# A change to a kernel

A Trainium2 kernel in Tile. Each change is traced through the code before it is run; then its result is given, and at the end why.

## The inputs

From the reference program:

~~~python
D_MODEL = 1024
BATCH = 1
SEQ = 512
DEPTH = 1
DEC_BATCH = 8
DEC_SEQ = 8
PAST_LEN = 2048
PAGE_SIZE = 128
BRANCH_W = D_MODEL // 2
N_BRANCH = 3
RET_HEADS = 4
RET_DV = BRANCH_W // RET_HEADS
RET_DK = RET_DV // 2
RET_W = RET_HEADS * RET_DV
RET_CHUNK = 128
ATT_HEADS = 8
ATT_KV_HEADS = 2
ATT_DH = BRANCH_W // ATT_HEADS
WINDOW = 128
CONV_DIM = BRANCH_W
CONV_W = 3
D_FF = 4 * D_MODEL
D_PLE = 256
EPS = 1e-6
IN_SPLITS = (RET_HEADS * RET_DK, RET_HEADS * RET_DK, RET_W, RET_W,
             ATT_HEADS * ATT_DH, ATT_KV_HEADS * ATT_DH, ATT_KV_HEADS * ATT_DH,
             CONV_DIM, CONV_DIM, CONV_DIM, N_BRANCH * D_MODEL)
N_IN = sum(IN_SPLITS)
kernel_name = 'hybrid_retention_swa_shortconv_decoder_step'
_drawn_inputs = setup_inputs
def setup_inputs(seed: int = 0) -> dict:
    key = jax.random.key(seed)
    ks = jax.random.split(key, 24)
    f32 = jnp.float32
    win = min(WINDOW, PAST_LEN)
    def nrm(k, shape, scale):
        return jax.random.normal(k, shape, f32) * scale
    def gain(k):
        return 1.0 + 0.05 * jax.random.normal(k, (DEPTH, D_MODEL), f32)
    return {
        'x_prompt': nrm(ks[0], (BATCH, SEQ, D_MODEL), 1.0),
        'x_sample': nrm(ks[1], (DEC_BATCH, DEC_SEQ, D_MODEL), 1.0),
        'p_prompt': nrm(ks[2], (DEPTH, BATCH, SEQ, D_PLE), 1.0),
        'p_sample': nrm(ks[3], (DEPTH, DEC_BATCH, DEC_SEQ, D_PLE), 1.0),
        'state_ret': nrm(ks[4], (DEPTH, DEC_BATCH, RET_HEADS, RET_DK, RET_DV), 1.0),
        'cache_win_k': nrm(ks[5], (DEPTH, DEC_BATCH, win, ATT_KV_HEADS, ATT_DH), 1.0),
        'cache_win_v': nrm(ks[6], (DEPTH, DEC_BATCH, win, ATT_KV_HEADS, ATT_DH), 1.0),
        'state_conv': nrm(ks[7], (DEPTH, DEC_BATCH, CONV_W - 1, CONV_DIM), 1.0),
        'g_mix_pre': gain(ks[8]),
        'w_in': nrm(ks[9], (DEPTH, D_MODEL, N_IN), D_MODEL ** -0.5),
        'conv_w': nrm(ks[10], (DEPTH, CONV_W, CONV_DIM), CONV_W ** -0.5),
        'attn_sinks': nrm(ks[11], (DEPTH, ATT_HEADS), 0.5),
        'w_branch': nrm(ks[12], (DEPTH, N_BRANCH, BRANCH_W, D_MODEL), BRANCH_W ** -0.5),
        'w_out': nrm(ks[13], (DEPTH, D_MODEL, D_MODEL), D_MODEL ** -0.5),
        'g_mix_post': gain(ks[14]),
        'g_ffn_pre': gain(ks[15]),
        'w_ff1': nrm(ks[16], (DEPTH, D_MODEL, D_FF), D_MODEL ** -0.5),
        'w_ff2': nrm(ks[17], (DEPTH, D_FF, D_MODEL), D_FF ** -0.5),
        'g_ffn_post': gain(ks[18]),
        'g_ple': gain(ks[19]),
        'w_ple_gate': nrm(ks[20], (DEPTH, D_MODEL, D_MODEL), D_MODEL ** -0.5),
        'w_ple_proj': nrm(ks[21], (DEPTH, D_PLE, D_MODEL), D_PLE ** -0.5),
    }
def setup_inputs(seed=0):
    import zlib
    import numpy as np
    out = dict(_drawn_inputs(seed))
    spreads = {}
    factors = {'attn_sinks': 4.232, 'g_ple': 23.482}
    for name, (base, spread) in spreads.items():
        noise = np.random.default_rng([zlib.crc32(name.encode()), seed]).standard_normal(out[name].shape)
        drawn = base * np.exp(spread * noise) if base else spread * noise
        out[name] = __import__('jax').numpy.asarray(drawn.astype(out[name].dtype))
    for name, factor in factors.items():
        out[name] = (out[name] * factor).astype(out[name].dtype)
    return out
~~~

## The kernel

This version passes the check below.

~~~python
from contextlib import ExitStack
import concourse.bass as bass
import concourse.tile as tile
from concourse import bass_utils, mybir
from concourse._compat import with_exitstack
F32 = mybir.dt.float32
F32R = mybir.dt.float32r
AF = mybir.ActivationFunctionType
ALU = mybir.AluOpType
AX = mybir.AxisListType
P = 128
T = 576
H = 288
NP = 512
EPS = 1e-6
SLOPES = [2.0 ** (-(h + 1)) for h in range(8)]
C_IDENT, C_DMASK, C_QDEC, C_KDEC, C_CDEC, C_DMS, C_QDS, C_KDS, C_DIST, C_ATTS, C_END = (
    0, 128, 640, 1152, 1156, 1158, 1414, 1446, 1478, 1734, 2118)
S_G, S_CW, S_SC, S_SINK, S_SINKS, S_END = 0, 40, 52, 116, 124, 125
def panels():
    out = []
    def cols(name, ms):
        for m in ms:
            out.append([(name, k, m) for k in range(8)])
    cols("rq", range(2))
    cols("rk", range(2))
    cols("rv", range(4))
    cols("rg", range(4))
    for t in range(4):
        cols("cc", [t])
        cols("ch", [t])
        cols("cb", [t])
    for n in ("conv", "ret", "att"):
        if n == "ret":
            cols("ak", [0])
            cols("av", [0])
            cols("aq", range(4))
        for mp in range(4):
            cols("g" + n, [2 * mp])
            out.append([("b" + n, k, m) for m in (2 * mp, 2 * mp + 1) for k in range(4)])
            cols("g" + n, [2 * mp + 1])
    cols("wo", range(8))
    out.append([("pp", k, m) for m in range(4) for k in range(2)])
    for c in range(4):
        cols("f1", range(8 * c, 8 * c + 8))
        out.extend([[("f2", 8 * c + k, m) for k in range(8)] for m in range(8)])
    out.append([("pp", k, m) for m in range(4, 8) for k in range(2)])
    cols("pg", range(8))
    return out
@with_exitstack
def decoder_step(ctx: ExitStack, tc: tile.TileContext, xT, pT, W, consts, smalls, s0q, s0t, ckT, cv,
                 yT, o_rp, o_rs, o_akT, o_avT, o_ck, o_cv, o_conv):
    nc = tc.nc
    V, A, G, PE = nc.vector, nc.scalar, nc.gpsimd, nc.tensor
    cpool = ctx.enter_context(tc.tile_pool(name="cpool", bufs=1))
    big = ctx.enter_context(tc.tile_pool(name="big", bufs=14))
    wst = ctx.enter_context(tc.tile_pool(name="wst", bufs=2))
    whi = ctx.enter_context(tc.tile_pool(name="whi", bufs=3))
    wlo = ctx.enter_context(tc.tile_pool(name="wlo", bufs=3))
    tmp = ctx.enter_context(tc.tile_pool(name="tmp", bufs=5))
    hlf = ctx.enter_context(tc.tile_pool(name="hlf", bufs=3))
    bgt = ctx.enter_context(tc.tile_pool(name="bgt", bufs=5))
    sml = ctx.enter_context(tc.tile_pool(name="sml", bufs=4))
    psum = ctx.enter_context(tc.tile_pool(name="psum", bufs=8, space=bass.MemoryType.PSUM))
    uid = [0]
    def nm(s):
        uid[0] += 1
        return f"{s}{uid[0]}"
    def bigt(dt=F32, s="big"):
        return big.tile([P, 4, T], dt, tag="big", name=nm(s))
    def tmpt(dt=F32):
        return tmp.tile([P, T], dt, tag="tmp", name=nm("tmp"))
    def bgtile(dt=F32):
        return bgt.tile([P, 512], dt, tag="bgt", name=nm("bgt"))
    def bank(s="ps"):
        return psum.tile([P, 512], F32, tag="ps", name=nm(s))
    def halft():
        return hlf.tile([P, H], F32, tag="hlf", name=nm("hlf"))
    class Act8:
        def __init__(self, dt=F32, s="a8", n=2):
            self.t = [bigt(dt, s) for _ in range(n)]
        def __call__(self, k):
            return self.t[k // 4][:, k % 4, :]
    plan = panels()
    wprep = {}
    def prep(j, pieces=1):
        if j >= len(plan) or j in wprep:
            return
        st = wst.tile([P, 8, P], F32, tag="wst", name=nm("wst"))
        hi = whi.tile([P, 8, P], F32R, tag="whi", name=nm("whi"))
        lo = wlo.tile([P, 8, P], F32R, tag="wlo", name=nm("wlo"))
        wprep[j] = (hi, lo)
        n = 8 // pieces
        for q in range(pieces):
            c = slice(n * q, n * q + n)
            nc.sync.dma_start(out=st[:, c, :].rearrange("p k m -> p (k m)"), in_=W[j][:, n * P * q:n * P * q + n * P])
            A.copy(out=hi[:, c, :], in_=st[:, c, :])
            V.tensor_tensor(out=lo[:, c, :], in0=st[:, c, :], in1=hi[:, c, :].bitcast(F32), op=ALU.subtract)
            yield
    pos = [0]
    def need(j):
        for _ in prep(j):
            pass
    def nextw(ahead=2):
        j = pos[0]
        for q in range(j, j + ahead + 1):
            need(q)
        pos[0] += 1
        return wprep.pop(j)
    bg = []
    def pump(n=1):
        for _ in range(n):
            while bg:
                try:
                    next(bg[0])
                    break
                except StopIteration:
                    bg.pop(0)
    def drain():
        while bg:
            pump()
    HS = (slice(0, H), slice(H, T))
    def mm(w, kw, ps, xh, xl, first, last):
        hi, lo = w
        for lhs, rhs, s, e in ((hi, xh, first, False), (hi, xl, False, False), (lo, xh, False, last)):
            for i, p in enumerate(ps):
                if p is not None:
                    PE.matmul(p[:, :H], lhsT=lhs[:, kw, :], rhs=rhs[:, HS[i]], start=s, stop=e)
    def unit(w, xh, xl, kws, ks, half=None):
        ps = [bank("pm") if half in (None, i) else None for i in range(2)]
        n = len(ks)
        for q in range(n):
            mm(w, kws[q], ps, xh(ks[q]), xl(ks[q]), q == 0, q == n - 1)
            if q % 4 == 3:
                pump()
        return ps
    def kgroup(ws, xh, xl, half=None):
        ps = [[bank("pm") if half in (None, i) else None for i in range(2)] for _ in ws]
        for k in range(8):
            for w, p in zip(ws, ps):
                mm(w, k, p, xh(k), xl(k), k == 0, k == 7)
        return ps
    sm = cpool.tile([P, S_END], F32, name="sm")
    A.dma_start(out=sm, in_=smalls)
    X = Act8(F32, "x")
    cst = cpool.tile([P, C_END], F32, name="cst")
    ident = cst[:, C_IDENT:C_IDENT + P]
    ones_d = cpool.tile([P, P], F32, name="ones_d")
    V.memset(ones_d, 1.0 / 1024.0)
    ones_h = cpool.tile([P, P], F32, name="ones_h")
    V.memset(ones_h, 1.0 / 128.0)
    mhalf = cpool.tile([P, 18], F32, name="mhalf")
    V.memset(mhalf, -0.5)
    def gain(i, k):
        return sm[:, S_G + 8 * i + k:S_G + 8 * i + k + 1]
    def rsqrt(v, w, out, c=1.0):
        nb = w // 32
        t1 = tmpt()
        V.transpose(t1[:, :w], v)
        tv = t1[:, :w].rearrange("p (b q) -> p b q", q=32)
        a = sml.tile([P, 18], F32, tag="rs_a", name=nm("rs_a"))
        b = sml.tile([P, 18], F32, tag="rs_b", name=nm("rs_b"))
        d = sml.tile([P, 18], F32, tag="rs_d", name=nm("rs_d"))
        a, b, d = a[:, :nb], b[:, :nb], d[:, :nb]
        V.tensor_scalar(a, tv[:, :, 0], EPS, None, op0=ALU.add)
        G.tensor_tensor(out=b, in0=a, in1=mhalf[:, :nb], op=ALU.pow)
        V.scalar_tensor_tensor(d, b, -0.5 * c, b, op0=ALU.mult, op1=ALU.mult)
        V.tensor_tensor(out=d, in0=d, in1=a, op=ALU.mult)
        t2 = tmpt()
        t2v = t2[:, :w].rearrange("p (b q) -> p b q", q=32)
        V.scalar_tensor_tensor(t2v, d.unsqueeze(2).to_broadcast([P, nb, 32]), 1.5 * c,
                               b.unsqueeze(2).to_broadcast([P, nb, 32]), op0=ALU.add, op1=ALU.mult)
        V.transpose(out, t2[:, :w])
    def stats(sq_sum, rb, i):
        p = bank("pb")
        PE.matmul(p[:, :H], lhsT=ones_d, rhs=sq_sum[:, HS[i]], start=True, stop=True)
        rsqrt(p[:, :H], H, rb[:, HS[i]])
    def sqsum(src, k, acc):
        if k == 0:
            A.activation(acc, src, AF.Square)
        else:
            s = tmpt()
            A.activation(s, src, AF.Square)
            V.tensor_tensor(out=acc, in0=acc, in1=s, op=ALU.add)
    def split_gain(src, gi, k, hi, lo):
        A.activation(hi, src, AF.Copy, scale=gain(gi, k))
        V.scalar_tensor_tensor(lo, src, gain(gi, k), hi.bitcast(F32), op0=ALU.mult, op1=ALU.subtract)
    def split(src, hi, lo):
        A.copy(out=hi, in_=src)
        V.tensor_tensor(out=lo, in0=src, in1=hi.bitcast(F32), op=ALU.subtract)
    def times_r(out, ps, r):
        for i in range(2):
            V.tensor_tensor(out=out[:, HS[i]], in0=ps[i][:, :H], in1=r[:, HS[i]], op=ALU.mult)
    XH, XL = Act8(F32R, "xh"), Act8(F32R, "xl")
    ss = cpool.tile([P, T], F32, tag="ss", name="ss1")
    rb = cpool.tile([P, T], F32, tag="rb", name="rb1")
    for k in range(8):
        A.dma_start(out=X(k), in_=xT[:, k, :])
    first = [prep(0, 4), prep(1, 4)]
    for k in range(8):
        if k % 2 == 0:
            for f in first:
                next(f)
        split_gain(X(k), 0, k, XH(k), XL(k))
    nc.sync.dma_start(out=cst, in_=consts)
    ps_first = kgroup([wprep.pop(0), wprep.pop(1)], XH, XL)
    pos[0] = 2
    for k in range(8):
        sqsum(X(k), k, ss)
    ident_k = list(range(8))
    ps_first.append(unit(nextw(), XH, XL, ident_k, ident_k))
    for i in range(2):
        stats(ss, rb, i)
    def z_unit():
        if ps_first:
            return ps_first.pop(0)
        return unit(nextw(), XH, XL, ident_k, ident_k)
    rq = bigt(F32, "rq")
    rk = bigt(F32, "rk")
    rv = bigt(F32, "rv")
    rg = bigt(F32, "rg")
    G.memset(rq, 0.0)
    for t in range(2):
        ps = z_unit()
        for hh in range(2):
            r = slice(64 * hh, 64 * hh + 64)
            for i in range(2):
                V.tensor_tensor(out=rq[r, 2 * t + hh, HS[i]], in0=ps[i][r, :H], in1=rb[r, HS[i]], op=ALU.mult)
    for t in range(2):
        times_r(rk[:, t, :], z_unit(), rb)
    for t in range(4):
        times_r(rv[:, t, :], z_unit(), rb)
    for t in range(4):
        z = tmpt()
        times_r(z, z_unit(), rb)
        th = tmpt()
        A.activation(th, z, AF.Tanh, scale=0.5)
        V.scalar_tensor_tensor(rg[:, t, :], th, 1.0, z, op0=ALU.add, op1=ALU.mult)
    RH, RL = bigt(F32R, "rh"), bigt(F32R, "rl")
    def ret_out(po, w, c0):
        ov = po[:, :4 * w]
        sq = bgtile()
        A.activation(sq[:, :4 * w], ov, AF.Square)
        yield
        pn = bank("pb")
        PE.matmul(pn[:, :4 * w], lhsT=ones_h, rhs=sq[:, :4 * w], start=True, stop=True)
        rs = bgtile()
        rsqrt(pn[:, :4 * w], 4 * w, rs[:, :4 * w], 0.5)
        t1 = bgtile()
        t1v = t1[:, :4 * w].rearrange("p (h i) -> p h i", h=4)
        V.tensor_tensor(out=t1v, in0=ov.rearrange("p (h i) -> p h i", h=4), in1=rg[:, :, c0:c0 + w], op=ALU.mult)
        V.tensor_tensor(out=t1[:, :4 * w], in0=t1[:, :4 * w], in1=rs[:, :4 * w], op=ALU.mult)
        split(t1v, RH[:, :, c0:c0 + w], RL[:, :, c0:c0 + w])
    def hrow(h):
        return slice(64 * (h % 2), 64 * (h % 2) + 64)
    def ret_gen():
        vt = big.tile([P, 4, T], F32, tag="big", name="vt")
        state = None
        for c in range(4):
            cs = slice(128 * c, 128 * c + 128)
            pv = bank("pb")
            for h in range(4):
                PE.transpose(pv[:, 128 * h:128 * h + 128], rv[:, h, cs], ident)
            vc = vt[:, c, :512]
            A.copy(out=vc, in_=pv)
            pst = bank("pb")
            for h in range(4):
                PE.matmul(pst[:, 128 * h:128 * h + 128], lhsT=rk[:, h // 2, cs], rhs=rq[:, h, cs],
                          start=True, stop=True)
            st = bgtile()
            V.tensor_tensor(out=st, in0=pst, in1=cst[:, C_DMASK:C_DMASK + 512], op=ALU.mult)
            pk = bank("pb")
            for hp in range(2):
                PE.transpose(pk[:, 128 * hp:128 * hp + 128], rk[:, hp, cs], ident)
            kd = bgtile()
            V.tensor_tensor(out=kd[:, :256].rearrange("p (h d) -> p h d", h=4),
                            in0=pk[:, :256].rearrange("p (h d) -> p h d", h=4),
                            in1=cst[:, C_KDEC:C_KDEC + 4].unsqueeze(2).to_broadcast([P, 4, 64]), op=ALU.mult)
            if c:
                qd = bgtile().rearrange("p (h i) -> p h i", h=4)
                V.tensor_tensor(out=qd, in0=rq[:, :, cs],
                                in1=cst[:, C_QDEC:C_QDEC + 512].rearrange("p (h i) -> p h i", h=4), op=ALU.mult)
            yield
            po = bank("pb")
            for h in range(4):
                o = po[:, 128 * h:128 * h + 128]
                PE.matmul(o, lhsT=vc[:, 128 * h:128 * h + 128], rhs=st[:, 128 * h:128 * h + 128], start=True, stop=c == 0)
                if c:
                    PE.matmul(o, lhsT=state[:, h // 2, :], rhs=qd[:, h, :], start=False, stop=True)
            yield
            pu = bank("pb")
            for h in range(4):
                PE.matmul(pu[hrow(h), 128 * (h // 2):128 * (h // 2) + 128], lhsT=kd[:, 64 * h:64 * h + 64],
                          rhs=vc[:, 128 * h:128 * h + 128], start=True, stop=True)
            new = sml.tile([P, 2, P], F32, tag="rstate", name=nm("rstate"), bufs=2)
            if c == 0:
                A.copy(out=new, in_=pu[:, :256].rearrange("p (h e) -> p h e", h=2))
            else:
                for hp in range(2):
                    V.scalar_tensor_tensor(new[:, hp, :], state[:, hp, :], cst[:, C_CDEC + hp:C_CDEC + hp + 1],
                                           pu[:, 128 * hp:128 * hp + 128], op0=ALU.mult, op1=ALU.add)
            state = new
            yield from ret_out(po, 128, 128 * c)
            yield
        G.dma_start(out=o_rp, in_=state)
        ts = slice(NP, T)
        pv = bank("pb")
        for h in range(4):
            PE.transpose(pv[:64, 128 * h:128 * h + 128], rv[:, h, ts], ident)
        vs = bgtile()
        A.copy(out=vs[:64, :], in_=pv[:64, :])
        pst = bank("pb")
        for h in range(4):
            PE.matmul(pst[:64, 64 * h:64 * h + 64], lhsT=rk[:, h // 2, ts], rhs=rq[:, h, ts],
                      start=True, stop=True)
        st = bgtile()
        V.tensor_tensor(out=st[:64, :256], in0=pst[:64, :256], in1=cst[:64, C_DMS:C_DMS + 256], op=ALU.mult)
        qbd = st[:, 256:].rearrange("p (h b g i) -> p h b g i", h=2, b=8, g=2)
        for h in range(4):
            V.tensor_tensor(out=qbd[:, h // 2, :, h % 2, :], in0=rq[:, h, ts].rearrange("p (b i) -> p b i", b=8),
                            in1=cst[:, C_QDS + 8 * h:C_QDS + 8 * h + 8].unsqueeze(1).to_broadcast([P, 8, 8]),
                            op=ALU.mult)
        yield
        pk = bank("pb")
        for hp in range(2):
            PE.transpose(pk[:64, 128 * hp:128 * hp + 128], rk[:, hp, ts], ident)
        ks = bgtile()
        A.copy(out=ks[:64, :256], in_=pk[:64, :256])
        po = bank("pb")
        for h in range(4):
            PE.matmul(po[:, 64 * h:64 * h + 64], lhsT=vs[:64, 128 * h:128 * h + 128], rhs=st[:64, 64 * h:64 * h + 64],
                      start=h == 0, stop=False, skip_group_check=True)
        yield
        pov = po[:, :256].rearrange("p (h b i) -> p h b i", h=4, b=8)
        for hp in range(2):
            for q in range(2):
                s0 = bgtile()
                nc.sync.dma_start(out=s0, in_=s0q[:, hp, 4 * q:4 * q + 4, :].rearrange("p b e -> p (b e)"))
                for b in range(4):
                    PE.matmul(pov[:, 2 * hp:2 * hp + 2, 4 * q + b, :], lhsT=s0[:, 128 * b:128 * b + 128],
                              rhs=qbd[:, hp, 4 * q + b, :, :], start=False, stop=True, skip_group_check=True)
                yield
        yield from ret_out(po, 64, NP)
        yield
        for h in range(4):
            kx = bgtile()
            V.tensor_tensor(out=kx[:64, :].rearrange("p (b d) -> p b d", b=8),
                            in0=ks[:64, 64 * h:64 * h + 64].unsqueeze(1).to_broadcast([64, 8, 64]),
                            in1=cst[:64, C_KDS + 8 * h:C_KDS + 8 * h + 8].unsqueeze(2).to_broadcast([64, 8, 64]),
                            op=ALU.mult)
            s0 = bgtile()
            nc.sync.dma_start(out=s0, in_=s0t[:, h, :])
            yield
            pu = bank("pb")
            PE.matmul(pu, lhsT=vs[:64, 128 * h:128 * h + 128], rhs=kx[:64, :], start=True, stop=True)
            cd = float((1.0 - 2.0 ** (-5.0 - h)) ** 8)
            V.scalar_tensor_tensor(s0, s0, cd, pu, op0=ALU.mult, op1=ALU.add)
            G.dma_start(out=o_rs[:, h, :], in_=s0)
    bg.append(ret_gen())
    CH, CL = bigt(F32R, "ch"), bigt(F32R, "cl")
    co = cpool.tile([P, 4, 18], F32, name="co")
    def conv_tile(t):
        def tap(j):
            return sm[:, S_CW + 3 * t + j:S_CW + 3 * t + j + 1]
        cc = tmpt()
        times_r(cc, z_unit(), rb)
        u = tmp.tile([P, 594], F32, tag="ubuf", name=nm("ubuf"), bufs=1)
        us = u[:, 514:].rearrange("p (b j) -> p b j", j=10)
        G.memset(u[:, 0:2], 0.0)
        G.tensor_copy(out=us[:, :, 0:2], in_=sm[:, S_SC + 16 * t:S_SC + 16 * t + 16].rearrange("p (b j) -> p b j", j=2))
        z = tmpt()
        times_r(z, z_unit(), rb)
        V.tensor_tensor(out=u[:, 2:514], in0=z[:, :NP], in1=cc[:, :NP], op=ALU.mult)
        V.tensor_tensor(out=us[:, :, 2:10], in0=z[:, NP:].rearrange("p (b j) -> p b j", j=8),
                        in1=cc[:, NP:].rearrange("p (b j) -> p b j", j=8), op=ALU.mult)
        y = tmpt()
        for yv, src in ((y[:, :NP], lambda j: u[:, j:j + NP]),
                        (y[:, NP:].rearrange("p (b j) -> p b j", j=8), lambda j: us[:, :, j:j + 8])):
            A.activation(yv, src(0), AF.Copy, scale=tap(0))
            V.scalar_tensor_tensor(yv, src(1), tap(1), yv, op0=ALU.mult, op1=ALU.add)
            V.scalar_tensor_tensor(yv, src(2), tap(2), yv, op0=ALU.mult, op1=ALU.add)
        G.tensor_copy(out=co[:, t, 0:2], in_=u[:, 512:514])
        G.tensor_copy(out=co[:, t, 2:18].rearrange("p (b j) -> p b j", j=2), in_=us[:, :, 8:10])
        cb = tmpt()
        times_r(cb, z_unit(), rb)
        V.tensor_tensor(out=y, in0=y, in1=cb, op=ALU.mult)
        split(y, CH[:, t, :], CL[:, t, :])
    for t in range(4):
        conv_tile(t)
    G.dma_start(out=o_conv, in_=co)
    def grow(g):
        return slice(64 * g, 64 * g + 64)
    def softmax(sv, nh, sink, rec):
        mx = sml.tile([P, 8], F32, tag="mx", name=nm("mx"))[:, :nh]
        nmx = sml.tile([P, 8], F32, tag="nmx", name=nm("nmx"))[:, :nh]
        den = sml.tile([P, 8], F32, tag="den", name=nm("den"))[:, :nh]
        es = sml.tile([P, 8], F32, tag="es", name=nm("es"))[:, :nh]
        V.tensor_reduce(out=mx, in_=sv, axis=AX.X, op=ALU.max)
        V.tensor_tensor(out=mx, in0=mx, in1=sink, op=ALU.max)
        V.tensor_scalar(nmx, mx, -1.0, None, op0=ALU.mult)
        for h in range(nh):
            A.activation(sv[:, h, :], sv[:, h, :], AF.Exp, bias=nmx[:, h:h + 1], accum_out=den[:, h:h + 1])
        V.tensor_tensor(out=es, in0=sink, in1=nmx, op=ALU.add)
        A.activation(es, es, AF.Exp)
        V.tensor_tensor(out=den, in0=den, in1=es, op=ALU.add)
        V.reciprocal(den, den)
        for h in range(nh):
            V.tensor_scalar(sv[:, h, :], sv[:, h, :], den[:, h:h + 1], None, op0=ALU.mult)
    def att_inputs():
        akv = bigt(F32, "akv")
        ak, av = akv[:, 0, :], akv[:, 1, :]
        avt = akv[:, 2:4, :].rearrange("p a b -> p (a b)")
        aq = bigt(F32, "aq")
        times_r(ak, z_unit(), rb)
        G.dma_start(out=o_akT, in_=ak[:, 384:])
        times_r(av, z_unit(), rb)
        G.dma_start(out=o_avT, in_=av[:, 384:])
        for t in range(4):
            ps = z_unit()
            for i in range(2):
                V.scalar_tensor_tensor(aq[:, t, HS[i]], ps[i][:, :H], 0.125, rb[:, HS[i]], op0=ALU.mult, op1=ALU.mult)
        return ak, av, avt, aq
    def att_gen(ak, av, avt, aq):
        AH, AL = ahl
        for q in range(2):
            pv = bank("pb")
            cs = range(4) if q == 0 else range(4, 5)
            for i, c in enumerate(cs):
                w = 128 if c < 4 else 64
                PE.transpose(pv[:w, 128 * i:128 * i + 128], av[:, 128 * c:128 * c + w], ident)
            if q == 0:
                A.copy(out=avt[:, :512], in_=pv)
            else:
                A.copy(out=avt[:64, 512:640], in_=pv[:64, :128])
        sink = sm[:, S_SINK:S_SINK + 8]
        def scores(n):
            w = 128 if n == 0 else 256
            k0 = max(0, 128 * (n - 1))
            s = bigt(F32, "s").rearrange("p a b -> p (a b)")[:, :8 * w].rearrange("p (h k) -> p h k", h=8)
            dist = cst[:, C_DIST + 256 - w:C_DIST + 256]
            for t in range(0, 4, 2):
                p = [bank("pb") for g in range(2)]
                for i in range(2):
                    for g in range(2):
                        PE.matmul(p[g][:, i * w:i * w + w], lhsT=aq[grow(g), t + i, 128 * n:128 * n + 128],
                                  rhs=ak[grow(g), k0:k0 + w], start=True, stop=True)
                for i in range(2):
                    for g in range(2):
                        h = 4 * g + t + i
                        V.scalar_tensor_tensor(s[:, h, :], dist, -SLOPES[h], p[g][:, i * w:i * w + w],
                                               op0=ALU.mult, op1=ALU.add)
                yield
            softmax(s, 8, sink, None)
            return s
        def values(n, s):
            nk = 1 if n == 0 else 2
            po = bank("pb")
            for kh in range(nk):
                chunk = n - nk + 1 + kh
                for g in range(2):
                    pt = bank("pb")
                    for t in range(4):
                        PE.transpose(pt[:, 128 * t:128 * t + 128], s[:, 4 * g + t, 128 * kh:128 * kh + 128], ident)
                    sb = bgtile()
                    A.copy(out=sb, in_=pt)
                    yield
                    PE.matmul(po[grow(g), :], lhsT=avt[:, 128 * chunk + 64 * g:128 * chunk + 64 * g + 64], rhs=sb,
                              start=kh == 0, stop=kh == nk - 1)
            pv = po.rearrange("p (t q) -> p t q", t=4)
            cs = slice(128 * n, 128 * n + 128)
            split(pv, AH[:, :, cs], AL[:, :, cs])
        ckv = [bigt(F32, "ckv").rearrange("p a b -> p (a b)")[:, :2048] for _ in range(1)][0]
        ck = ckv[:, :1024].rearrange("p (b s) -> p b s", b=8)
        cvv = ckv[:, 1024:].rearrange("p (b s) -> p b s", b=8)
        nc.sync.dma_start(out=ck, in_=ckT)
        nc.sync.dma_start(out=cvv, in_=cv)
        aqs = avt[:, 640:896]
        V.tensor_copy(out=aqs.rearrange("p (b t i) -> p t b i", b=8, t=4),
                      in_=aq[:, :, NP:].rearrange("p t (b i) -> p t b i", b=8))
        yield
        sq = [bgtile()[:, :384].rearrange("p (n k) -> p n k", n=2) for _ in range(2)]
        for q in range(2):
            p = bank("pb")
            for n in (2 * q, 2 * q + 1):
                c0 = 192 * (n % 2)
                for j in range(4):
                    b, g = 2 * n + j // 2, j % 2
                    lhs = aqs[grow(g), 32 * b:32 * b + 32]
                    PE.matmul(p[32 * j:32 * j + 32, c0:c0 + 128], lhsT=lhs, rhs=ck[grow(g), b, :], start=True, stop=True,
                              tile_position=(64 * g, 32 * j))
                for j in range(4):
                    b, g = 2 * n + j // 2, j % 2
                    lhs = aqs[grow(g), 32 * b:32 * b + 32]
                    PE.matmul(p[32 * j:32 * j + 32, c0 + 128:c0 + 192], lhsT=lhs, rhs=ak[grow(g), NP:], start=True,
                              stop=True, tile_position=(64 * g, 32 * j))
            pq = p[:, :384].rearrange("p (n k) -> p n k", n=2)
            V.tensor_tensor(out=sq[q][:, :, :128], in0=pq[:, :, :128],
                            in1=cst[:, C_ATTS:C_ATTS + 128].unsqueeze(1).to_broadcast([P, 2, 128]), op=ALU.add)
            V.tensor_tensor(out=sq[q][:, :, 128:], in0=pq[:, :, 128:],
                            in1=cst[:, C_ATTS + 128 + 128 * q:C_ATTS + 256 + 128 * q].rearrange("p (n k) -> p n k", n=2),
                            op=ALU.add)
            softmax(sq[q], 2, sm[:, S_SINKS:S_SINKS + 1].to_broadcast([P, 2]), None)
            yield
        yield
        pt = bank("pb")
        for n in range(4):
            PE.transpose(pt[:, 128 * n:128 * n + 128], sq[n // 2][:, n % 2, :128], ident)
        sc = bgtile()
        A.copy(out=sc, in_=pt)
        pt = bank("pb")
        for n in range(4):
            PE.transpose(pt[:64, 128 * n:128 * n + 128], sq[n // 2][:, n % 2, 128:], ident)
        sn = bgtile()
        A.copy(out=sn[:64, :], in_=pt[:64, :])
        yield
        po = bank("pb")
        snv = sn.rearrange("p (n b g c) -> p n b g c", n=4, b=2, g=2)
        for g in range(2):
            PE.matmul(po[grow(g), :256].rearrange("p (a c) -> p a c", a=8), lhsT=avt[:64, 512 + 64 * g:576 + 64 * g],
                      rhs=snv[:64, :, :, g, :].rearrange("p n b c -> p (n b) c"),
                      start=True, stop=False, skip_group_check=True)
        for b in range(8):
            for g in range(2):
                c0 = 128 * (b // 2) + 64 * (b % 2) + 32 * g
                PE.matmul(po[grow(g), 32 * b:32 * b + 32], lhsT=cvv[:, b, 64 * g:64 * g + 64], rhs=sc[:, c0:c0 + 32],
                          start=False, stop=True, skip_group_check=True)
        pv = po[:, :256].rearrange("p (b t i) -> p t b i", b=8, t=4)
        y = bgtile()
        yv = y[:, :256].rearrange("p (t b i) -> p t b i", t=4, b=8)
        A.copy(out=yv, in_=pv)
        y4 = y[:, :256].rearrange("p (t c) -> p t c", t=4)
        split(y4, AH[:, :, NP:], AL[:, :, NP:])
        G.dma_start(out=o_ck, in_=ck[:, :, 8:])
        G.dma_start(out=o_cv, in_=cvv[8:, :, :])
        prev = None
        for n in range(4):
            s = yield from scores(n)
            if prev is not None:
                yield from values(n - 1, prev)
            prev = s
        yield from values(3, prev)
    acc = Act8(F32, "acc")
    MH, ML = None, None
    bh_bl = {"conv": (CH, CL), "ret": (RH, RL)}
    for n, name in enumerate(("conv", "ret", "att")):
        if n == 1:
            att_in = att_inputs()
            drain()
            ahl = bh_bl["att"] = bigt(F32R, "ah"), bigt(F32R, "al")
            bg.append(att_gen(*att_in))
        if n == 2:
            drain()
            MH, ML = Act8(F32R, "mh"), Act8(F32R, "ml")
        bh, bl = bh_bl[name]
        wb = None
        for m in range(8):
            gps = unit(nextw(), XH, XL, ident_k, ident_k)
            z = tmpt()
            times_r(z, gps, rb)
            A.activation(z, z, AF.Tanh, scale=0.5)
            if m % 2 == 0:
                wb = nextw()
            bps = unit(wb, lambda k: bh[:, k, :], lambda k: bl[:, k, :], [4 * (m % 2) + k for k in range(4)], range(4))
            dst = acc(m) if n == 0 else tmpt()
            for i in range(2):
                V.scalar_tensor_tensor(dst[:, HS[i]], z[:, HS[i]], 1.0, bps[i][:, :H], op0=ALU.add, op1=ALU.mult)
            if n:
                V.tensor_tensor(out=acc(m), in0=acc(m), in1=dst, op=ALU.add)
            if n == 2:
                A.activation(MH(m), acc(m), AF.Copy, scale=0.5)
                V.scalar_tensor_tensor(ML(m), acc(m), 0.5, MH(m).bitcast(F32), op0=ALU.mult, op1=ALU.subtract)
    X1 = Act8(F32, "x1")
    for k in range(8):
        nc.sync.dma_start(out=X1(k), in_=xT[:, k, :])
    pps = []
    def pp_inputs():
        php = bigt(F32R, "php")
        PH, PL = php[:, 0:2, :], php[:, 2:4, :]
        for k in range(2):
            t = tmpt()
            nc.sync.dma_start(out=t, in_=pT[:, k, :])
            A.activation(PH[:, k, :], t, AF.Copy, scale=0.5)
            V.scalar_tensor_tensor(PL[:, k, :], t, 0.5, PH[:, k, :].bitcast(F32), op0=ALU.mult, op1=ALU.subtract)
        return PH, PL
    def pp_unit(w, m, pp, PH, PL):
        ps = unit(w, lambda k: PH[:, k, :], lambda k: PL[:, k, :], [2 * m, 2 * m + 1], range(2))
        for i in range(2):
            A.copy(out=pp[:, m, HS[i]], in_=ps[i][:, :H])
    def addsq(ssx, src, i, first):
        if first:
            A.activation(ssx[:, HS[i]], src, AF.Square)
        else:
            t = halft()
            A.activation(t, src, AF.Square)
            V.tensor_tensor(out=ssx[:, HS[i]], in0=ssx[:, HS[i]], in1=t, op=ALU.add)
    def handover(hin, lin, evac, src, gn, tag):
        php = pp_inputs()
        pp = bigt(F32, "pp")
        pps.append(pp)
        XH, XL = Act8(F32R, "xh" + tag), Act8(F32R, "xl" + tag)
        ra = cpool.tile([P, T], F32, tag="rb", name="ra" + tag)
        rn = cpool.tile([P, T], F32, tag="rn", name="rn" + tag)
        ssn = cpool.tile([P, T], F32, tag="ssn", name="ssn" + tag)
        def residual(i, ks):
            for k in ks:
                h, t = HS[i], halft()
                V.tensor_tensor(out=t, in0=src(k)[:, h], in1=ra[:, h], op=ALU.mult)
                V.tensor_tensor(out=X1(k)[:, h], in0=X1(k)[:, h], in1=t, op=ALU.add)
                split_gain(X1(k)[:, h], gn, k, XH(k)[:, h], XL(k)[:, h])
        def squares(i):
            for k in range(8):
                addsq(ssn, X1(k)[:, HS[i]], i, k == 0)
        w = []
        for q in range(3):
            w.append(nextw())
            evac(5 + q, unit(w[q], hin, lin, ident_k, ident_k, 0), 0)
        for q in range(3):
            ps = unit(w[q], hin, lin, ident_k, ident_k, 1)
            if q == 0:
                stats(evac.ss, ra, 0)
                residual(0, range(0, 3))
            evac(5 + q, ps, 1)
            residual(0, range(3 * q, min(3 * q + 3, 8)) if q else ())
        wp = nextw()
        for m in range(4):
            pp_unit(wp, m, pp, *php)
        stats(evac.ss, ra, 1)
        squares(0)
        w = [nextw(0)]
        pa, pb = [unit(w[0], XH, XL, ident_k, ident_k, 0)], []
        w.append(nextw(0))
        w.append(nextw(0))
        residual(1, range(8))
        pa.append(unit(w[1], XH, XL, ident_k, ident_k, 0))
        stats(ssn, rn, 0)
        pa.append(unit(w[2], XH, XL, ident_k, ident_k, 0))
        squares(1)
        for q in range(3):
            pb.append(unit(w[q], XH, XL, ident_k, ident_k, 1))
        need(pos[0])
        stats(ssn, rn, 1)
        return XH, XL, rn, [[a[0], b[1]] for a, b in zip(pa, pb)]
    mix = Act8(F32, "mix")
    def evac_mix(m, ps, half=None):
        for i in range(2):
            if half in (None, i):
                A.activation(mix(m)[:, HS[i]], ps[i][:, :H], AF.Copy, scale=gain(1, m))
                addsq(evac_mix.ss, ps[i][:, :H], i, m == 0)
    evac_mix.ss = cpool.tile([P, T], F32, tag="ss", name="ss2")
    for m in range(5):
        evac_mix(m, unit(nextw(), MH, ML, ident_k, ident_k))
    XH, XL, rb, ps_first = handover(MH, ML, evac_mix, mix, 2, "2")
    f = Act8(F32, "f")
    def evac_f(m, ps, half=None, c=3):
        for i in range(2):
            if half in (None, i):
                fm = f(m)[:, HS[i]]
                if c == 0:
                    A.copy(out=fm, in_=ps[i][:, :H])
                else:
                    V.tensor_tensor(out=fm, in0=fm, in1=ps[i][:, :H], op=ALU.add)
                if c == 3:
                    addsq(evac_f.ss, fm, i, m == 0)
                    A.activation(fm, fm, AF.Copy, scale=gain(3, m))
    evac_f.ss = cpool.tile([P, T], F32, tag="ss", name="ss4")
    for c in range(4):
        FH, FL = Act8(F32R, "fh"), Act8(F32R, "fl")
        for m in range(8):
            ps = z_unit()
            t = tmpt()
            for i in range(2):
                V.scalar_tensor_tensor(t[:, HS[i]], ps[i][:, :H], 0.0, rb[:, HS[i]], op0=ALU.max, op1=ALU.mult)
            A.activation(FH(m), t, AF.Square)
            V.tensor_tensor(out=t, in0=t, in1=t, op=ALU.mult)
            V.tensor_tensor(out=FL(m), in0=t, in1=FH(m).bitcast(F32), op=ALU.subtract)
        for m in range(8 if c < 3 else 5):
            evac_f(m, unit(nextw(), FH, FL, ident_k, ident_k), None, c)
    XH, XL, rb, ps_first = handover(FH, FL, evac_f, f, 4, "3")
    for m in range(8):
        if m == 7:
            w = nextw()
            ps = [unit(w, XH, XL, ident_k, ident_k, i)[i] for i in range(2)]
        else:
            ps = z_unit()
        z = tmpt()
        for i in range(2):
            zi = z[:, HS[i]]
            V.tensor_tensor(out=zi, in0=ps[i][:, :H], in1=rb[:, HS[i]], op=ALU.mult)
            A.activation(zi, zi, AF.Tanh, scale=0.5)
            V.scalar_tensor_tensor(zi, zi, 1.0, pps[m // 4][:, m % 4, HS[i]], op0=ALU.add, op1=ALU.mult)
            V.tensor_tensor(out=X1(m)[:, HS[i]], in0=X1(m)[:, HS[i]], in1=zi, op=ALU.add)
            nc.sync.dma_start(out=yT[:, m, HS[i]], in_=X1(m)[:, HS[i]])
def _constants():
    import numpy as np
    c = np.zeros((P, C_END), np.float64)
    lg = np.log1p(-np.exp2(-5.0 - np.arange(4)))
    i = np.arange(128)
    c[:, C_IDENT:C_IDENT + P] = np.eye(P)
    diff = i[None, :] - i[:, None]
    for h in range(4):
        c[:, C_DMASK + 128 * h:C_DMASK + 128 * h + 128] = np.where(diff >= 0, np.exp(lg[h] * np.maximum(diff, 0)), 0) / 8
        r = slice(64 * (h % 2), 64 * (h % 2) + 64)
        c[:, C_QDEC + 128 * h:C_QDEC + 128 * h + 128] = np.exp(lg[h] * (i + 1.0))
        c[:, C_KDEC + h] = np.exp(lg[h] * (127.0 - i)) / 8
        c[r, C_CDEC + h // 2] = np.exp(lg[h] * 128)
        j = np.arange(64)
        same = (j[:, None] // 8 == j[None, :] // 8) & (j[None, :] >= j[:, None])
        c[:64, C_DMS + 64 * h:C_DMS + 64 * h + 64] = np.where(
            same, np.exp(lg[h] * np.maximum(j[None, :] - j[:, None], 0)), 0) / 8
        c[:, C_QDS + 8 * h:C_QDS + 8 * h + 8] = np.exp(lg[h] * (np.arange(8) + 1.0))
        c[:64, C_KDS + 8 * h:C_KDS + 8 * h + 8] = np.where(
            j[:, None] // 8 == np.arange(8)[None, :], np.exp(lg[h] * (7.0 - j % 8))[:, None], 0) / 8
    dist = 128 + i[:, None] - np.arange(256)[None, :]
    c[:, C_DIST:C_DIST + 256] = np.where((dist >= 0) & (dist < 128), dist, 1e32)
    for p in range(P):
        j, t, q = p // 32, (p % 32) // 8, p % 8
        slope = SLOPES[4 * (j % 2) + t]
        for n in range(4):
            b = 2 * n + j // 2
            o = C_ATTS + 128 + 64 * n
            dc = 128 + q - i
            c[p, C_ATTS:C_ATTS + 128] = np.where(dc < 128, -slope * dc, -1e30)
            k = np.arange(64)
            dn = q - k % 8
            c[p, o:o + 64] = np.where((k // 8 == b) & (dn >= 0), -slope * dn, -1e30)
    return c.astype(np.float32)
_OUTS = [("yT", (P, 8, T)), ("o_rp", (P, 2, P)), ("o_rs", (P, 4, 512)), ("o_akT", (P, 192)), ("o_avT", (P, 192)),
         ("o_ck", (P, 8, 120)), ("o_cv", (120, 8, P)), ("o_conv", (P, 4, 18))]
def kernel(x_prompt, x_sample, p_prompt, p_sample, state_ret, cache_win_k, cache_win_v, state_conv,
           g_mix_pre, w_in, conv_w, attn_sinks, w_branch, w_out, g_mix_post,
           g_ffn_pre, w_ff1, w_ff2, g_ffn_post, g_ple, w_ple_gate, w_ple_proj):
    import numpy as np
    import concourse.bacc as _bacc
    from concourse.bass_utils import run_bass_kernel_spmd as _run
    a = np.asarray
    def feature_major(xp, xs):
        x = np.concatenate([a(xp).reshape(NP, -1), a(xs).reshape(T - NP, -1)], axis=0)
        return np.ascontiguousarray(x.T.reshape(-1, P, T).transpose(1, 0, 2))
    w = a(w_in)[0]
    heads = [64 * (4 * g + t) + d for t in range(4) for g in range(2) for d in range(64)]
    wb = a(w_branch)[0]
    mats = {
        "rq": w[:, 0:256], "rk": w[:, 256:512], "rv": w[:, 512:1024], "rg": w[:, 1024:1536],
        "aq": w[:, 1536:2048][:, heads], "ak": w[:, 2048:2176], "av": w[:, 2176:2304],
        "cb": w[:, 2304:2816], "cc": w[:, 2816:3328], "ch": w[:, 3328:3840],
        "gret": w[:, 3840:4864], "gatt": w[:, 4864:5888], "gconv": w[:, 5888:6912],
        "bret": wb[0], "batt": wb[1][heads], "bconv": wb[2],
        "wo": a(w_out)[0], "f1": a(w_ff1)[0], "f2": a(w_ff2)[0], "pg": a(w_ple_gate)[0], "pp": a(w_ple_proj)[0],
    }
    plan = panels()
    W = np.empty((len(plan), P, 8, P), np.float32)
    for j, tiles in enumerate(plan):
        for q, (name, k, m) in enumerate(tiles):
            W[j, :, q, :] = mats[name][128 * k:128 * k + 128, 128 * m:128 * m + 128]
    s0 = a(state_ret)[0]
    sinks = a(attn_sinks)[0]
    smalls = np.concatenate(
        [a(g)[0].reshape(8, P).T for g in (g_mix_pre, g_mix_post, g_ffn_pre, g_ffn_post, g_ple)]
        + [a(conv_w)[0].reshape(3, 4, P).transpose(2, 1, 0).reshape(P, 12),
           a(state_conv)[0].reshape(8, 2, 4, P).transpose(3, 2, 0, 1).reshape(P, 64),
           np.broadcast_to(sinks[None, :], (P, 8)),
           np.broadcast_to(sinks.reshape(1, 2, 4, 1), (2, 2, 4, 8)).reshape(P, 1)], axis=1)
    arrays = {
        "xT": feature_major(x_prompt, x_sample),
        "pT": feature_major(a(p_prompt)[0], a(p_sample)[0]),
        "W": W.reshape(len(plan), P, 8 * P),
        "consts": _constants(),
        "smalls": smalls,
        "s0q": s0.reshape(8, 2, 2, 64, P).transpose(2, 3, 1, 0, 4).reshape(P, 2, 8, P),
        "s0t": s0.transpose(3, 1, 0, 2).reshape(P, 4, 512),
        "ckT": a(cache_win_k)[0].reshape(8, P, P).transpose(2, 0, 1),
        "cv": a(cache_win_v)[0].reshape(8, P, P).transpose(1, 0, 2),
    }
    arrays = {n: np.ascontiguousarray(v) for n, v in arrays.items()}
    nc = _bacc.Bacc("TRN2", target_bir_lowering=False, num_devices=1)
    args = [nc.dram_tensor("in_" + n, v.shape, F32, kind="ExternalInput").ap() for n, v in arrays.items()]
    args += [nc.dram_tensor("out_" + n, s, F32, kind="ExternalOutput").ap() for n, s in _OUTS]
    with tile.TileContext(nc) as tc:
        decoder_step(tc, *args)
    r = _run(nc, [{"in_" + n: v for n, v in arrays.items()}], core_ids=[0])
    o = {n: a(r.results[0]["out_" + n]) for n, _ in _OUTS}
    y = o["yT"].transpose(2, 1, 0).reshape(T, 1024)
    win = []
    for new, old in ((o["o_akT"], o["o_ck"].transpose(1, 2, 0)), (o["o_avT"], o["o_cv"].transpose(1, 0, 2))):
        new = new.T
        win.append((new[:128].reshape(1, 1, 128, 2, 64),
                    np.concatenate([old, new[128:].reshape(8, 8, P)], axis=1).reshape(1, 8, 128, 2, 64)))
    conv = o["o_conv"]
    conv_p = conv[:, :, :2].transpose(2, 1, 0).reshape(1, 1, 2, 512)
    conv_s = conv[:, :, 2:].reshape(P, 4, 8, 2).transpose(2, 3, 1, 0).reshape(1, 8, 2, 512)
    ret_p = o["o_rp"].reshape(2, 64, 2, P).transpose(2, 0, 1, 3).reshape(1, 1, 4, 64, P)
    ret_s = o["o_rs"].reshape(P, 4, 8, 64).transpose(2, 1, 3, 0).reshape(1, 8, 4, 64, P)
    outs = (y[:NP].reshape(1, NP, 1024), y[NP:].reshape(8, 8, 1024), ret_p, win[0][0], win[1][0], conv_p,
            ret_s, win[0][1], win[1][1], conv_s)
    return tuple(np.ascontiguousarray(v) for v in outs)
~~~

## The check

Each version is built for the chip and then run in the instruction-level simulator with its race detector on. The run must end, and the outputs must be finite and agree with the reference within bounds. A version can fail by a data race, a semaphore race, a deadlock, NaN or inf, wrong values, a read of memory that it has not written, or a refusal by the build. The simulator fills memory that was never written with NaN and refuses most reads of bytes that still belong to an earlier tile. Tile gives a tile its slot at its first write; tiles of one tag take their slots in the order in which the code first writes them, while other ready work may be reordered; a deadlock over slots is found when the kernel is built.

## Change 1, to the kernel above

~~~diff
--- before.py
+++ after.py
@@ -194,13 +194,16 @@
     XH, XL = Act8(F32R, "xh"), Act8(F32R, "xl")
     ss = cpool.tile([P, T], F32, tag="ss", name="ss1")
     rb = cpool.tile([P, T], F32, tag="rb", name="rb1")
+    first = [prep(0, 2), prep(1, 2)]
     for k in range(8):
-        A.dma_start(out=X(k), in_=xT[:, k, :])
-    first = [prep(0, 4), prep(1, 4)]
-    for k in range(8):
-        if k % 2 == 0:
-            for f in first:
-                next(f)
+        if k in (0, 4):
+            next(first[0])
+        if k in (0, 1):
+            nc.sync.dma_start(out=X(k), in_=xT[:, k, :])
+        elif k % 2 == 0:
+            nc.sync.dma_start(out=X.t[k // 4][:, k % 4:k % 4 + 2, :], in_=xT[:, k:k + 2, :])
+        if k in (0, 4):
+            next(first[1])
         split_gain(X(k), 0, k, XH(k), XL(k))
     nc.sync.dma_start(out=cst, in_=consts)
     ps_first = kgroup([wprep.pop(0), wprep.pop(1)], XH, XL)
@@ -211,7 +214,12 @@
     ps_first.append(unit(nextw(), XH, XL, ident_k, ident_k))
     for i in range(2):
         stats(ss, rb, i)
+    waiting = []
     def z_unit():
+        if waiting:
+            ps_first.append(unit(nextw(), XH, XL, ident_k, ident_k))
+            drain()
+            waiting.clear()
         if ps_first:
             return ps_first.pop(0)
         return unit(nextw(), XH, XL, ident_k, ident_k)
@@ -241,6 +249,7 @@
         ov = po[:, :4 * w]
         sq = bgtile()
         A.activation(sq[:, :4 * w], ov, AF.Square)
+        yield
         yield
         pn = bank("pb")
         PE.matmul(pn[:, :4 * w], lhsT=ones_h, rhs=sq[:, :4 * w], start=True, stop=True)
@@ -281,12 +290,14 @@
                 V.tensor_tensor(out=qd, in0=rq[:, :, cs],
                                 in1=cst[:, C_QDEC:C_QDEC + 512].rearrange("p (h i) -> p h i", h=4), op=ALU.mult)
             yield
+            yield
             po = bank("pb")
             for h in range(4):
                 o = po[:, 128 * h:128 * h + 128]
                 PE.matmul(o, lhsT=vc[:, 128 * h:128 * h + 128], rhs=st[:, 128 * h:128 * h + 128], start=True, stop=c == 0)
                 if c:
                     PE.matmul(o, lhsT=state[:, h // 2, :], rhs=qd[:, h, :], start=False, stop=True)
+            yield
             yield
             pu = bank("pb")
             for h in range(4):
@@ -301,6 +312,7 @@
                                            pu[:, 128 * hp:128 * hp + 128], op0=ALU.mult, op1=ALU.add)
             state = new
             yield from ret_out(po, 128, 128 * c)
+            yield
             yield
         G.dma_start(out=o_rp, in_=state)
         ts = slice(NP, T)
@@ -321,6 +333,7 @@
                             in1=cst[:, C_QDS + 8 * h:C_QDS + 8 * h + 8].unsqueeze(1).to_broadcast([P, 8, 8]),
                             op=ALU.mult)
         yield
+        yield
         pk = bank("pb")
         for hp in range(2):
             PE.transpose(pk[:64, 128 * hp:128 * hp + 128], rk[:, hp, ts], ident)
@@ -331,6 +344,7 @@
             PE.matmul(po[:, 64 * h:64 * h + 64], lhsT=vs[:64, 128 * h:128 * h + 128], rhs=st[:64, 64 * h:64 * h + 64],
                       start=h == 0, stop=False, skip_group_check=True)
         yield
+        yield
         pov = po[:, :256].rearrange("p (h b i) -> p h b i", h=4, b=8)
         for hp in range(2):
             for q in range(2):
@@ -340,7 +354,9 @@
                     PE.matmul(pov[:, 2 * hp:2 * hp + 2, 4 * q + b, :], lhsT=s0[:, 128 * b:128 * b + 128],
                               rhs=qbd[:, hp, 4 * q + b, :, :], start=False, stop=True, skip_group_check=True)
                 yield
+                yield
         yield from ret_out(po, 64, NP)
+        yield
         yield
         for h in range(4):
             kx = bgtile()
@@ -350,6 +366,7 @@
                             op=ALU.mult)
             s0 = bgtile()
             nc.sync.dma_start(out=s0, in_=s0t[:, h, :])
+            yield
             yield
             pu = bank("pb")
             PE.matmul(pu, lhsT=vs[:64, 128 * h:128 * h + 128], rhs=kx[:64, :], start=True, stop=True)
@@ -614,31 +631,41 @@
         for q in range(3):
             w.append(nextw())
             evac(5 + q, unit(w[q], hin, lin, ident_k, ident_k, 0), 0)
+        def later(f, *a):
+            yield
+            f(*a)
+            yield
+        bg.append(later(stats, evac.ss, ra, 0))
+        pump()
         for q in range(3):
             ps = unit(w[q], hin, lin, ident_k, ident_k, 1)
-            if q == 0:
-                stats(evac.ss, ra, 0)
-                residual(0, range(0, 3))
             evac(5 + q, ps, 1)
-            residual(0, range(3 * q, min(3 * q + 3, 8)) if q else ())
+            residual(0, ((), (0, 1), (2, 3))[q])
         wp = nextw()
-        for m in range(4):
-            pp_unit(wp, m, pp, *php)
+        pp_unit(wp, 0, pp, *php)
+        residual(0, (4, 5))
+        pp_unit(wp, 1, pp, *php)
+        residual(0, (6, 7))
+        pp_unit(wp, 2, pp, *php)
         stats(evac.ss, ra, 1)
         squares(0)
+        pp_unit(wp, 3, pp, *php)
         w = [nextw(0)]
         pa, pb = [unit(w[0], XH, XL, ident_k, ident_k, 0)], []
         w.append(nextw(0))
         w.append(nextw(0))
-        residual(1, range(8))
+        residual(1, range(4))
         pa.append(unit(w[1], XH, XL, ident_k, ident_k, 0))
         stats(ssn, rn, 0)
+        residual(1, range(4, 8))
         pa.append(unit(w[2], XH, XL, ident_k, ident_k, 0))
         squares(1)
         for q in range(3):
             pb.append(unit(w[q], XH, XL, ident_k, ident_k, 1))
         need(pos[0])
-        stats(ssn, rn, 1)
+        bg.append(later(stats, ssn, rn, 1))
+        pump()
+        waiting.append(1)
         return XH, XL, rn, [[a[0], b[1]] for a, b in zip(pa, pb)]
     mix = Act8(F32, "mix")
     def evac_mix(m, ps, half=None):
~~~

### Trace

1. The hunks in order.
 - Start: `prep(0, 4)` and `prep(1, 4)` become two pieces each. X is loaded on the sync queue, as two singles and three pairs.
 - `z_unit`: a `waiting` list. When it is set, one more unit is computed (tag "ps"), then `drain()`.
 - `ret_out` and `ret_gen`: every yield is doubled, with no new buffer.
 - `handover`: `later` defers `stats(evac.ss, ra, 0)` and `stats(ssn, rn, 1)` into `bg`. Residuals are respread, `pp_unit` calls are interleaved, and `waiting.append(1)` is added.

2. Start. Does every X row arrive before `split_gain` reads it? k=0 and k=1 load rows 0 and 1. k=2 loads `X.t[0][:, 2:4, :]` from `xT[:, 2:4, :]`. k=4 loads `X.t[1][:, 0:2, :]`, and k=6 loads `X.t[1][:, 2:4, :]`. Rows 3, 5 and 7 come with their pair. Each load stands before its reader, and for each pair load source and destination are both [128, 2, 576].

3. Are weights 0 and 1 complete? With pieces=2, n=4. The first `next` writes c=0:4 from columns 0:512, and the second writes c=4:8 from 512:1024. Each generator is advanced at k=0 and k=4, so both pieces exist before `kgroup` pops them. The "wst" tag has two slots for two tiles. "big" holds X, XH and XL, six of 14 slots, whatever the interleaving.

4. Doubled yields. The "big" tag is tight. Apart from X, the tiles first written up to `acc(4)` are XH/XL 4, rq/rk/rv/rg 4, RH/RL 2, CH/CL 2, acc 2 and vt 1, which is 15 against 14. Does the slower generator keep vt too long? A chunk now takes 8 pumps: setup at 8c+1, `po` at 8c+3, `pu` at 8c+5. The last vt read, at c=3, is at pump 29. The conv tiles give 12 units × 2 = 24 pumps. Gate m=0 gives 2 and its branch unit 1, so 27, and m=1 reaches 30. vt's last reader is therefore traced at m=1, three trips before `acc(4)`.

5. At n=1, `att_inputs` writes akv and aq before `drain()`. CH and CL have had their last reads. At most twelve tiles remain (XH/XL 4, rq..rg 4, RH/RL 2, acc 2), so two more make at most 14. Every RH/RL write is traced before `bh_bl["ret"]` is read. The bgt and rstate tiles come only from the generator in this stretch, in unchanged relative order. Its banks across a yield are at most `po`, next to two foreground banks.

6. `handover`, first deferral. `bg` is empty after the earlier drain or after att_gen finishes (`drain()` at n=2). `bg.append(later(...)); pump()` stops at the first yield. In `unit(w[0], ..., 1)` the pump at q=3 runs `stats(evac.ss, ra, 0)`, and the pump at q=7 ends the generator. Half 0 of `evac.ss` is complete, since the three half-0 evacs came before. `residual(0, ...)` first has work at q=1, after `ra` half 0 is written.

7. Are all residuals covered? Half 0: (), (0,1), (2,3), then (4,5), (6,7), eight in all before `squares(0)`. Half 1: `range(4)` and `range(4, 8)`, after `stats(evac.ss, ra, 1)` and before `squares(1)` and the half-1 units. Units of half 0 read XH half 0 only, finished by `residual(0, (6, 7))`. Four `pp_unit` calls remain, m=0..3. The values hold.

8. End of `handover`. `pa` holds three half-0 banks and `pb` three half-1 banks: six "ps" tiles awaiting their consumers. Then `bg.append(later(stats, ssn, rn, 1)); pump()` again runs only up to the first yield. `need(pos[0])` preps a weight and touches no PSUM.

9. The first `z_unit()` after it, in the f1 loop at c=0, m=0. `waiting` is non-empty, so `ps_first.append(unit(nextw(), ...))` runs before anything is popped. `unit` takes two tiles by `bank("pm")`, first written at q=0. Live tiles: 6 + 2 = 8. The pool is `bufs=8`, each tile [128, 512] F32, one 2 KiB bank, and PSUM has 8 banks per partition. All are in use.

10. In the same unit, q=3 calls `pump()`, which runs `stats(ssn, rn, 1)`. There `p = bank("pb")` is a ninth tile of tag "ps", first written by `PE.matmul(p[:, :H], lhsT=ones_d, ...)`. It needs one of the eight slots released. Who releases one? Earlier tiles (evac, pp, the earlier stats) can finish and have freed theirs, but the eight counted are later than those.

11. Can a consumer be scheduled ahead and free a bank? The first is `V.scalar_tensor_tensor(t[:, HS[i]], ps[i][:, :H], 0.0, rb[:, HS[i]], ...)`. For i=0 it needs only `rn` half 0, already written by `stats(ssn, rn, 0)`, so its data are ready. Its output `t` is `tmpt()`, tag "tmp". Inside the deferred stats, `rsqrt` takes t1 and t2 of the same tag, first written earlier in code order. `V.transpose(t1[:, :w], v)` reads the ninth bank. First writes within a tag keep code order, so `t` cannot be written until t1 has been, and t1 waits for the matmul that has no bank. The half-1 consumers also need `rn` half 1, which that stats produces.

12. Does the rest of unit four help? Its k=4..7 matmuls may finish, but its two banks are read only by a later trip (m=3), behind the same "tmp" order. The cycle stands: stats matmul needs a bank release, the release needs the m=0 consumer, the consumer's `t` follows t1, and t1 needs the stats matmul. Before the change, stats ran with six banks held and took a seventh.

13. Remaining places. `drain()` in `z_unit` finds `bg` empty, since q=7 ended the generator. `XH`, `XL` and `ps_first` are the outer names, rebound by the time of the call. The second handover repeats the cycle at m=0 of the last loop, where `z = tmpt()` follows the deferred t1 and t2. The weight count stays right there: three, plus one in advance, plus m=4..6, plus m=7.

14. Weighing: loads, residual coverage and the slower generator all close. The ninth PSUM tile demanded while eight wait on its result is certain on every schedule that keeps the per-tag order, and is met when the kernel is built. The forecast is a deadlock over slots.

Verdict before the run: it deadlocks (chance of passing: 5 in 100).

### Result

The version deadlocked.

~~~text
DeadlockException: Deadlock detected!
Tile pb815_6043 (needed by I-6044, InstMatmult from kernel.py::176) is waiting for a slot of tag 'ps' of pool 'psum' (bufs=8); all of that tag's slots are held by pm768_5760, pm776_5811, pm787_5870, pm795_5917, pm796_5942, pm797_5967, pm813_6017, pm814_6018.
Tile whi832_6168 (needed by I-6171, InstTensorCopy from kernel.py::97) is waiting for a slot of tag 'whi' of pool 'whi' (bufs=3); all of that tag's slots are held by whi808_6006, whi811_6012, whi826_6106.
Tile wst843_6291 (needed by I-6294, InstDMACopy from kernel.py::96) is waiting for a slot of tag 'wst' of pool 'wst' (bufs=2); all of that tag's slots are held by wst831_6167, wst837_6229.
If the tiles on a line above must be live at the same time, raise bufs= for their tag or give some of them another tag.
  line 805, in kernel: with tile.TileContext(nc) as tc:
~~~

## Trying a fix

Steps 9 to 12 found it. `pb815` is the ninth tile; holders `pm768`, `pm776`, `pm787` and `pm795` to `pm797` are step 8's six, `pm813` and `pm814` the fourth unit's two. The `whi` and `wst` lines follow. A repair must postpone one bank past the stats.

~~~diff
--- before.py
+++ after.py
@@ -218,6 +218,9 @@
     def z_unit():
         if waiting:
-            ps_first.append(unit(nextw(), XH, XL, ident_k, ident_k))
+            w = nextw()
+            lower = unit(w, XH, XL, ident_k, ident_k, 0)
             drain()
+            upper = unit(w, XH, XL, ident_k, ident_k, 1)
+            ps_first.append([lower[0], upper[1]])
             waiting.clear()
         if ps_first:
~~~

The half-0 pass brings the held banks to seven, and the deferred stats takes the eighth. Its `V.transpose` frees that bank without any f1 consumer, so the half-1 pass can take it. Both handovers use this `z_unit`, and one weight still serves both halves. No spare bank remains until the m=0 consumers run, but those then have `rn` complete. A fault later in the kernel, hidden by the deadlock, is the remaining risk. Chance of passing: 88 in 100.

The patched version passed the check.

The run confirms the patch for the check, though it was not run on a chip. It cures the fault: stats stays deferred, but half 1 now waits for a bank until the first `V.transpose` of stats has read the stats bank; the rest of `rsqrt` can still overlap with that half. "A repair must postpone one bank" is too strong: by the same count, reading the three half-0 banks before the deferred stats would also free slots. One `z_unit` serves both handovers; no other place shows the slip.

## Why change 1 failed

The deciding rule, from the check's description, is that tiles of one tag are first written in code order. It acts twice: on `ps`, where the deferred stats asks after all eight banks are taken, and on `tmp`, where a half-0 reader whose data are ready stands behind that stats. Before the change, stats finished its trace inside `handover`, ahead of any unit that could take the last two banks.

On a chip. The build stops while the instructions are being ordered, so no program exists and nothing reaches a chip.

The trace in hindsight. The forecast was right. Steps 9 and 10 decide the case, and their count of banks holds against the message. One detail of step 10 is false: not all eight banks are later than the earlier stats, since the first two of `pa`, `pm768` and `pm776`, are taken before `stats(ssn, rn, 0)`. That stats frees its bank all the same, so the count of eight stands.

Step 11 supplies the `tmp` order that keeps a ready half-0 reader from freeing a bank. It fits, but the message names no `tmp` tile. Step 12's remark that unit four's matmuls may finish is supported: by the name count its weight would be whi799, which is not among the `whi` holders.

The failing build stopped at the first handover, so the repeat that step 13 foresees at the second was not seen. The patched version passes through both.

To carry over. When a change defers a computation that needs a slot of a tag, such as a PSUM bank, count the slots held at the point where it resumes. If all are held, at least one must be freed by uses that do not wait for that computation, either for its result or through another tag's first-write order.
